# Two-layer trunk with two attention branches, convolution, gated merge and feed-forward

A Trainium2 kernel in raw Bass, and a series of changes to it. Each change is traced through the code, then its result is given.

Each of the two layers streams 140 weight units from DRAM into four `raw` slots. ScalarE and GpSimd split every unit into a `w_hi` and a `w_lo` part, two slots each, and TensorE accumulates three products per weight block (`w_hi` with the high and low activation parts, `w_lo` with the high part) in PSUM banks. VectorE evacuates the banks into rotary embedding, softmax, convolution, gating and residual sums, with ScalarE supplying copies, `Exp` and `Tanh`. Attention heads are threaded between the weight units by slot number. All ordering between engines rests on counting semaphores: a `Tally` turns a layer and an item index into the count to wait for, and `unit_steps` counts two steps per weight unit.

## The inputs

The reference program's inputs, by name, type and shape:

~~~text
x: float32 [1, 512, 1024]
mix_norm_g: float32 [2, 1024]
w_in: float32 [2, 1024, 6912]
attn_sinks: float32 [2, 8]
conv_b_w: float32 [2, 3, 512]
rel_bias: float32 [2, 8, 320]
w_o_a: float32 [2, 512, 1024]
w_o_b: float32 [2, 512, 1024]
w_o_c: float32 [2, 512, 1024]
w_out: float32 [2, 1024, 1024]
ffn_norm_g: float32 [2, 1024]
w_up: float32 [2, 1024, 5632]
ffn_conv_w: float32 [2, 3, 5632]
w_down: float32 [2, 2816, 1024]
final_norm_g: float32 [1024]
~~~

## The kernel

This version passes the check below. Parts that the changes do not touch are left out, as marked.

~~~python
from contextlib import ExitStack
import numpy as np
import concourse.bass as bass
from concourse import mybir
F32 = mybir.dt.float32
F32R = mybir.dt.float32r
ALU = mybir.AluOpType
ACT = mybir.ActivationFunctionType
P = 128
D_MODEL = 1024
SEQ = 512
DEPTH = 2
CHUNK = 64
HEAD_DIM = 64
A_Q_HEADS = 8
A_KV_HEADS = 2
B_CHANNELS = 512
C_HEADS = 8
C_REL_MAX = 256
C_REL_SIZE = CHUNK + C_REL_MAX
D_FF = 2816
TAPS = 3
ROPE_THETA = 10000.0
EPS = 1e-6
MASKED = -1e30
NO_MAX_YET = 3e38
KT = D_MODEL // P
TT = SEQ // P
HALF = P // 2
PAIRS = 4
FF_T = D_FF // P
SCALE = HEAD_DIM ** -0.5
TILES = 8
U_A = 0
U_C = U_A + 6
U_B = U_C + 12
U_MERGE = U_B + 12
U_OUT = U_MERGE + 36
U_UP = U_OUT + KT
U_DOWN = U_UP + 2 * FF_T
UNITS = U_DOWN + FF_T * KT // TILES
assert UNITS % 4 == 0 and U_OUT % 2 == 0 and U_UP % 2 == 0
RAW_SLOTS, HI_SLOTS, LO_SLOTS = 4, 2, 2
PROJ_BANKS = 3
SCORE_BANK, PT_BANK, O_BANK = 3, 5, 7
MS_BANK, RB_BANK = 5, 6
O_OUT = U_MERGE + 3 * 2 * KT
O_UP = O_OUT + KT
O_DOWN = O_UP + 2 * FF_T
OUTS = O_DOWN + KT
A_START = U_C + 1
C_START = U_MERGE + 14
PG2, PGN, PCB, PCF = 0, KT, 2 * KT, 2 * KT + 4 * TAPS
PSK = PCF + 2 * FF_T * TAPS
NPAR = PSK + A_Q_HEADS
REL_EXT = 2 * SEQ
class Tally:
    def __init__(self, sem, per_layer, credit=0):
        self.sem, self.per_layer, self.credit = sem, per_layer, credit
    def after(self, l, n):
        return l * self.per_layer + (n + (1 + self.credit))
def merge_group(u):
    g, part = divmod(u - U_MERGE, 3)
    return g // 4, g % 4, part
def unit_outs(u):
    if u < U_MERGE:
        return [u]
    g, part = divmod(u - U_MERGE, 3)
    first = U_MERGE + 4 * g
    return [[first], [first + 1], [first + 2, first + 3]][part]
def head_at(slot):
    for off, start in ((0, A_START), (8, C_START)):
        h = slot - start
        if 0 <= h < 8 + 2:
            return off, (h if h < 8 else None), (h - 1 if 0 <= h - 1 < 8 else None), (h - 2 if 0 <= h - 2 < 8 else None)
    return None
def split_head(slot):
    for off, start in ((0, A_START), (8, C_START)):
        if 0 <= slot + 1 - start < 8:
            return off, slot + 1 - start
    return None
def item(off, h, t):
    return (off + h) * TT + t
def key_tiles(off, t):
    return list(range(max(t - 1, 0), t + 1)) if off == 0 else list(range(t + 1))
def build_trunk(nc, xT, weights, g_first, params, rope, rel, outT):
    ctx = ExitStack()
    with ctx:
        def sb(name, shape, dt=F32):
            return ctx.enter_context(nc.sbuf_tensor(name, shape, dt))
        def sem(name):
            return ctx.enter_context(nc.semaphore(name))
        rel_ext_dram = nc.dram_tensor("rel_ext_dram", [DEPTH * C_HEADS, REL_EXT], F32, kind="Internal").ap()
# ... lines 94 to 122 left out
        def view(name, base, start, shape, dt=F32):
            return nc.alloc_sbuf_tensor_at(name, [P] + shape, dt, offset=base + 4 * start)
        T = SEQ
# ... lines 126 to 149 left out
        psum = ctx.enter_context(nc.psum_tensor("psum", [P, 8, SEQ], F32))
# ... lines 151 to 157 left out
        scores_done = Tally(sem("scores_done"), 16 * TT)
        probt_done = Tally(sem("probt_done"), 16 * TT)
        vt_done = Tally(sem("vt_done"), 5)
        pv_done = Tally(sem("pv_done"), 8)
        sumsq_done = Tally(sem("sumsq_done"), 2)
        rb_done = Tally(sem("rb_done"), 2)
        hi_ready = Tally(sem("hi_ready"), UNITS - 1, -1)
        xhi_ready = Tally(sem("xhi_ready"), 2 * KT)
        sq_ready = Tally(sem("sq_ready"), 2 * KT)
        rnorm_ready = Tally(sem("rnorm_ready"), 2)
        rot_done = Tally(sem("rot_done"), 5)
        v_ready = Tally(sem("v_ready"), 5)
        tapb_done = Tally(sem("tapb_done"), 4)
# ... lines 171 to 182 left out
        ms_ready = Tally(sem("ms_ready"), 2)
        par_ready = Tally(sem("par_ready"), 1)
        nsink_ready = Tally(sem("nsink_ready"), 1)
        rope_mul = Tally(sem("rope_mul"), 10)
        qk_ready = Tally(sem("qk_ready"), 5)
        convb = Tally(sem("convb"), 20)
        qk_lo_ready = Tally(sem("qk_lo_ready"), 16)
        logits_ready = Tally(sem("logits_ready"), 16 * TT)
        denom_done = Tally(sem("denom_done"), 8 * TT)
        recip_done = Tally(sem("recip_done"), 16 * TT)
        prob_ready = Tally(sem("prob_ready"), 16 * TT)
        o_lo_ready = Tally(sem("o_lo_ready"), 8)
        merged_sum = Tally(sem("merged_sum"), 2 * KT)
        mix_lo_ready = Tally(sem("mix_lo_ready"), KT)
        ff_vec = Tally(sem("ff_vec"), 7 * FF_T)
        out_ready = sem("out_ready")
        hi0_ready = Tally(sem("hi0_ready"), 1)
        lo_ready = Tally(sem("lo_ready"), UNITS, RAW_SLOTS)
        rtok_ready = Tally(sem("rtok_ready"), 2)
        def prob_t(h, kts, q, nq):
            if h % 2 == 0:
                at, first, step = prob_t_soft, 0, 3 * P
            elif kts[-1] < 2:
                at, first, step = prob_t_ybc, 0, 3 * P
            else:
                at, first, step = prob_t_soft, 13 * P - 4 * P, P
            start = first + kts[0] * step + q
            if len(kts) == 1:
                return at[:, start:start + nq]
            origin = at[:, start:start + nq]
            return bass.AP(tensor=origin.tensor, offset=origin.offset,
                           ap=[origin.ap[0], [step, len(kts)], origin.ap[1]])
        def head_rows(off, h):
            own, other = HALF * (h % 2), HALF * (1 - h % 2)
            own, other = slice(own, own + HALF), slice(other, other + HALF)
            return own, other, (qa if off == 0 else qc)[own, h // 2, :], ka[own, :] if off == 0 else kc[own, h // 2, :]
        def hi_used(l, u):
            return unit_steps.after(l, 2 * u)
        def unit_done(l, u):
            return unit_steps.after(l, 2 * u + 1)
        def wait(eng, tally, l, n):
            eng.wait_ge(tally.sem, tally.after(l, n))
        def hi_wait(eng, l, u):
            if isinstance(u, int) and u == 0:
                wait(eng, hi0_ready, l, 0)
            else:
                wait(eng, hi_ready, l, u)
        def load_x(eng, i):
            eng.dma_start(x[:, 2 * i:2 * i + 2, :], xT.rearrange("(k p) t -> p k t", p=P)[:, 2 * i:2 * i + 2, :]
                          ).then_inc(x_in[i], 16)
        block = ctx.enter_context(nc.Block())
        @block.sync
        def _(sp):
            def load_units(l, quad):
                for slot in range(RAW_SLOTS):
                    u = quad * RAW_SLOTS + slot
                    sp.wait_ge(lo_ready.sem, lo_ready.after(l, u - RAW_SLOTS))
                    if isinstance(u, int) and u == 1:
                        sp.wait_ge(x_in[2], 16)
                    sp.dma_start(raw[:, slot, :],
                                 weights[bass.ds(l * UNITS + u, 1)].rearrange("a p n -> p (a n)")
                                 ).then_inc(raw_in[slot], 16)
            def load_rope(l):
                sp.wait_ge(unit_steps.sem, unit_steps.after(l, -1))
                sp.dma_start(rope_sb[:], rope).then_inc(rope_in, 16)
            def load_bias(l):
                sp.wait_ge(rel_stored, 16)
                rows = bass.AP(tensor=rel_ext_dram.tensor, offset=0,
                               ap=[[C_HEADS * REL_EXT, DEPTH], [1, P], [REL_EXT, C_HEADS], [1, SEQ]])
                sp.dma_start(bias[:], rows[bass.ds(l, 1)].rearrange("a p h n -> (a p) h n")).then_inc(bias_in, 16)
            load_x(sp, 0)
            with sp.Fori(0, DEPTH) as l:
                load_units(l, 0)
                load_rope(l)
                with sp.Fori(1, U_B // RAW_SLOTS + 1) as q:
                    load_units(l, q)
                load_bias(l)
                with sp.Fori(U_B // RAW_SLOTS + 1, UNITS // RAW_SLOTS) as q:
                    load_units(l, q)
            for k in range(KT):
                sp.wait_ge(out_ready, k + 1)
                sp.dma_start(outT.rearrange("(k p) t -> p k t", p=P)[:, k, :],
                             x_out[:, k, :]).then_inc(out_stored, 16)
            sp.wait_ge(out_stored, 16 * KT)
        @block.gpsimd
        def _(pool):
            pool.sem_inc(lo_ready.sem, lo_ready.credit)
            nc.gpsimd.memset(ident[:], 0.0).then_inc(zeros_set, 1)
            pool.wait_ge(zeros_set, 1)
            nc.gpsimd.affine_select(out=ident[:], in_=ident[:], compare_op=ALU.not_equal, fill=1.0, base=0,
                                    pattern=[[-1, P]], channel_multiplier=1).then_inc(ident_set, 1)
            def lo_part(l, u, raw_slot):
                hi_wait(pool, l, u)
                pool.wait_ge(unit_steps.sem, unit_done(l, u - LO_SLOTS))
                slot = raw_slot % 2
                nc.gpsimd.tensor_tensor(w_lo[:, slot, :], raw[:, raw_slot, :],
                                        w_hi[:, slot, :].bitcast(F32), ALU.subtract).then_inc(lo_ready.sem, 1)
            def first_hi_part(l):
                pool.wait_ge(unit_steps.sem, hi_used(l, -HI_SLOTS))
                wait(pool, lo_ready, l, -HI_SLOTS)
                pool.wait_ge(raw_in[0], l * (16 * (UNITS // RAW_SLOTS)) + 16)
                nc.gpsimd.tensor_tensor(w_hi[:, 0, :], raw[:, 0, :],
                                        ones[:, 0:1].to_broadcast([P, TILES * P]), ALU.mult).then_inc(hi0_ready.sem, 1)
            def row_factors(l, norm):
                wait(pool, ms_ready, l, norm)
                nc.gpsimd.tensor_tensor(r_tok[:], ms[:], minus_half[:], ALU.pow).then_inc(rtok_ready.sem, 1)
            pool.wait_ge(consts_set, 1)
            with pool.Fori(0, DEPTH) as l:
                first_hi_part(l)
                lo_part(l, 0, 0)
                lo_part(l, 1, 1)
                row_factors(l, 0)
                with pool.Fori(0, (U_UP - 2) // 4) as q:
                    for j in range(2, 6):
                        lo_part(l, q * 4 + j, j % 4)
                lo_part(l, U_UP, U_UP % 4)
                lo_part(l, U_UP + 1, (U_UP + 1) % 4)
                row_factors(l, 1)
                with pool.Fori((U_UP + 2) // 4, UNITS // 4) as q:
                    for j in range(4):
                        lo_part(l, q * 4 + j, j)
            row_factors(DEPTH, 0)
        @block.scalar
        def _(act):
            def hi_part(l, u, raw_slot):
                act.wait_ge(unit_steps.sem, hi_used(l, u - HI_SLOTS))
                wait(act, lo_ready, l, u - HI_SLOTS)
                act.wait_ge(raw_in[raw_slot], l * (16 * (UNITS // 4)) + (u - raw_slot) * 4 + 16)
                nc.scalar.copy(w_hi[:, raw_slot % 2, :], raw[:, raw_slot, :]).then_inc(hi_ready.sem, 1)
            def hi_of_x(k, gain):
                nc.scalar.activation(xg_hi[:, k, :], x[:, k, :], ACT.Identity, scale=gain).then_inc(xhi_ready.sem, 1)
            def square(k):
                nc.scalar.activation(sq_sum[:] if k == 0 else tmp[k % 2][:, 2:], x[:, k, :], ACT.Square
                                     ).then_inc(sq_ready.sem, 1)
            def split_x(norm, k, gain):
                if (norm, k) == (0, KT - 1):
                    square(k)
                    hi_of_x(k, gain)
                else:
                    hi_of_x(k, gain)
                    square(k)
            def row_factor_out(l, norm):
                wait(act, rb_done, l, norm)
                nc.scalar.copy(rnorm[:], psum[:, RB_BANK, :]).then_inc(rnorm_ready.sem, 1)
            def rotate(l, u):
                wait(act, evac, l, u)
                for q in range(4):
                    r = nc.scalar.copy(wide[2 + u % 2][32 * q:32 * q + 32, :],
                                       wide[u % 2][32 * (q ^ 1):32 * (q ^ 1) + 32, :])
                r.then_inc(rot_done.sem, 1)
            def split_qk_hi(l, slot):
                if not split_head(slot):
                    return
                off, h = split_head(slot)
                own, other, q, k = head_rows(off, h)
                if h == 0:
                    if off == 0:
                        wait(act, qk_ready, l, 4)
                    else:
                        wait(act, evac, l, U_C + 7)
                if off or h > 1:
                    wait(act, scores_done, l, item(off, h, TT - 1) - 2 * TT)
                if off or h < 2:
                    nc.scalar.copy(k_twice[own, h % 2, :], k)
                    nc.scalar.copy(k_twice[other, h % 2, :], k)
                nc.scalar.copy(q_split[own, h % 2, :], q).then_inc(qk_hi_ready.sem, 1)
            def softmax_stage(l, slot):
                stages = head_at(slot)
                if not stages:
                    split_qk_hi(l, slot)
                    return
                off, h_s, h_t, h_v = stages
                if h_v is not None and h_v % 2:
                    pair = (off + h_v) // 2
                    hi = ya_hi if off == 0 else ybc_hi
                    wait(act, pv_done, l, pair)
                    nc.scalar.copy(hi[:, h_v // 2, :], psum[:, O_BANK, :]).then_inc(o_hi_ready.sem, 1)
                for t in range(TT):
                    if t == 2:
                        split_qk_hi(l, slot)
                    if h_t is not None:
                        n, kts = item(off, h_t, t), key_tiles(off, t)
                        wait(act, probt_done, l, n)
                        parts = [[k for k in kts if k < 2], [k for k in kts if k >= 2]] if h_t % 2 else [kts]
                        for part in filter(None, parts):
                            at = (part[0] - kts[0]) * P
                            src = psum[:, PT_BANK + n % 2, at:at + len(part) * P]
                            if len(part) > 1:
                                src = src.rearrange("p (k q) -> p k q", q=P)
                            m = nc.scalar.copy(prob_t(h_t, part, t * P, P), src)
                        m.then_inc(probt_ready.sem, 1)
                    if h_s is not None:
                        n, width = item(off, h_s, t), len(key_tiles(off, t)) * P
                        wait(act, logits_ready, l, n)
                        nc.scalar.activation(prob[t][:, 0:width], prob[t][:, 0:width], ACT.Exp, scale=-1.0,
                                             bias=neg_max[:, n:n + 1], accum_out=denom[:, n:n + 1]
                                             ).then_inc(exp_done.sem, 1)
                        if off == 0:
                            head = h_s // 2 + 4 * (h_s % 2)
                            nc.scalar.activation(sink_e[:, n:n + 1], neg_sink[:, head:head + 1], ACT.Exp, scale=-1.0,
                                                 bias=neg_max[:, n:n + 1]).then_inc(sink_done.sem, 1)
            act.dma_start(g0[:], g_first).then_inc(g_in, 16)
            act.dma_start(rel_tab[0:DEPTH * C_HEADS, :], rel).then_inc(rel_in, 16)
            for i in range(1, 4):
                load_x(act, i)
            act.dma_start(par_all[:], params.rearrange("l p n -> p l n")).then_inc(par_in, 16)
            act.wait_ge(g_in, 16)
            for k in range(KT):
                act.wait_ge(x_in[k // 2], 16)
                hi_of_x(k, g0[:, k:k + 1])
            act.wait_ge(rel_built, 3)
            act.dma_start(rel_ext_dram, rel_ext[0:DEPTH * C_HEADS, :]).then_inc(rel_stored, 16)
            for k in range(KT):
                if k > 2:
                    act.wait_ge(sum_step.sem, k - 2)
                square(k)
            with act.Fori(0, DEPTH) as l:
                for u in range(1, HI_SLOTS):
                    hi_part(l, u, u)
                for u in range(U_OUT):
                    hi_part(l, u + HI_SLOTS, (u + HI_SLOTS) % 4)
                    if u == 1:
                        row_factor_out(l, 0)
                        rotate(l, 0)
                    if 1 <= u < 5:
# ... lines 408 to 424 left out
                                                 ).then_inc(tapb_done.sem, 1)
                        if part == 2:
                            wait(act, convb, l, 5 * c + 3)
                            nc.scalar.copy(ybc_hi[:, c, :], wide[2 + c % 2][:]).then_inc(yb_hi_ready.sem, 1)
                    if U_MERGE <= u < U_OUT:
                        br, mp, part = merge_group(u)
                        if part < 2:
                            wait(act, evac, l, unit_outs(u)[0])
                            nc.scalar.activation(tmp[2 + part][:, 2:], tmp[part][:, 2:], ACT.Tanh, scale=0.5
                                                 ).then_inc(gate_ready.sem, 1)
                        elif br == 2:
                            for m in (2 * mp, 2 * mp + 1):
                                wait(act, merged_sum, l, KT + m)
                                nc.scalar.activation(mix_hi[:, m, :], merged[:, m, :], ACT.Identity, scale=0.5
                                                     ).then_inc(mix_hi_ready.sem, 1)
                    softmax_stage(l, u + 1)
                for k in range(KT):
                    hi_part(l, U_OUT + HI_SLOTS + k, (U_OUT + HI_SLOTS + k) % 4)
                    wait(act, evac, l, O_OUT + k)
                    split_x(1, k, par[:, PG2 + k:PG2 + k + 1])
                def up_pair(i, b, first=False):
                    for j in range(2):
                        hi_part(l, U_UP + HI_SLOTS + 2 * b + j + i * 4, (U_UP + HI_SLOTS + 2 * b + j) % 4)
                        if first and j == 0:
                            row_factor_out(l, 1)
                        wait(act, evac, l, O_UP + 2 * b + j + i * 4)
                        nc.scalar.activation(wide[2 * b + j][:], tmp[2 * b + j][:, 2:], ACT.Identity,
                                             scale=par[:, bass.ds(i * 6 + (PCF + 3 * (FF_T * j + b) + 2), 1)]
                                             ).then_inc(ff_act.sem, 1)
                    wait(act, ff_vec, l, 7 * b + 2 + i * 14)
                    nc.scalar.activation(wide[4 + b][:], wide[2 * b][:], ACT.Tanh, scale=0.5).then_inc(ff_act.sem, 1)
                    wait(act, ff_vec, l, 7 * b + 5 + i * 14)
                    nc.scalar.copy(ff_hi[:, bass.ds(i * 2 + b, 1), :].rearrange("p a t -> p (a t)"), wide[4 + b][:]
# ... lines 458 to 463 left out
                for u in range(U_DOWN, UNITS):
                    if u + HI_SLOTS < UNITS:
                        hi_part(l, u + HI_SLOTS, (u + HI_SLOTS) % 4)
                    for k in range(KT):
                        if (k * FF_T + FF_T - 1) // TILES == u - U_DOWN:
                            wait(act, evac, l, O_DOWN + k)
                            split_x(0, k, par[:, PGN + k:PGN + k + 1])
            row_factor_out(DEPTH, 0)
        @block.tensor
        def _(pe):
            pe.sem_inc(unit_steps.sem, unit_steps.credit)
            pe.wait_ge(consts_set, 1)
            pe.wait_ge(ident_set, 1)
            def weight_unit(l, u, slot, tiles, before=None, gap=None):
                hi_wait(pe, l, u)
                for i, (dst, a_hi, a_lo, first, _) in enumerate(tiles):
                    if gap and i in (0, 3, 6):
                        gap(i // 3)
                    if before:
                        before(i)
                    w = w_hi[:, slot, i * P:(i + 1) * P]
                    nc.tensor.matmul(dst, w, a_hi, start=first, stop=False)
                    m = nc.tensor.matmul(dst, w, a_lo, start=False, stop=False)
                m.then_inc(unit_steps.sem, 1)
                if gap:
                    gap(3)
                wait(pe, lo_ready, l, u)
                for i, (dst, a_hi, _, _, last) in enumerate(tiles):
                    m = nc.tensor.matmul(dst, w_lo[:, slot, i * P:(i + 1) * P], a_hi, start=False, stop=last)
                m.then_inc(unit_steps.sem, 1)
            def x_tiles(bank):
                return [(psum[:, bank, :], xg_hi[:, k, :], xg_lo[:, k, :], k == 0, k == KT - 1) for k in range(KT)]
            def x_waits(l, norm):
                def before(k):
                    wait(pe, xhi_ready, l, norm * KT + k)
                    wait(pe, xlo_ready, l, norm * KT + k)
                return before
            def sum_squares(l, norm):
                wait(pe, sum_step, l, (norm + 1) * (KT - 1) - 1)
                for t in range(TT):
                    m = nc.tensor.matmul(psum[:, MS_BANK, t:t + 1], sq_sum[:, t * P:(t + 1) * P], ones[:],
                                         start=True, stop=True)
                m.then_inc(sumsq_done.sem, 1)
            def spread_row_factors(l, norm):
                wait(pe, rtok_ready, l, norm)
                for t in range(TT):
                    m = nc.tensor.matmul(psum[:, RB_BANK, t * P:(t + 1) * P],
                                         r_tok[:, t:t + 1].to_broadcast([P, P]), ident[:], start=True, stop=True)
                m.then_inc(rb_done.sem, 1)
            def scores(l, off, h, t):
# ... lines 514 to 516 left out
                if t == 0:
                    wait(pe, qk_lo_ready, l, off + h)
                    if off and h == 0:
                        wait(pe, v_ready, l, 4)
# ... lines 521 to 542 left out
                def product(h, kt, q, nq, first, last):
                    rows = head_rows(off, h)[0]
                    v = va[:, kt, rows] if off == 0 else vc[:, kt, h * HALF:(h + 1) * HALF]
                    return nc.tensor.matmul(psum[rows, O_BANK, q:q + nq], v, prob_t(h, [kt], q, nq),
                                            start=first, stop=last)
# ... lines 548 to 585 left out
            with pe.Fori(0, DEPTH) as l:
                for u in range(U_OUT):
                    outs = unit_outs(u)
                    for o in outs:
                        pe.wait_ge(evac.sem, evac.after(l, o - (PROJ_BANKS if o >= PROJ_BANKS else PROJ_BANKS + 1)))
                    before = x_waits(l, 0) if u == 0 else None
                    if len(outs) == 1:
                        tiles = x_tiles(outs[0] % PROJ_BANKS)
                    else:
# ... lines 595 to 598 left out
                        if mp == 0:
# ... lines 600 to 602 left out
                            else:
                                wait(pe, o_hi_ready, l, 3 if br == 1 else 7)
                                wait(pe, o_lo_ready, l, 3 if br == 1 else 7)
                    weight_unit(l, u, u % 2, tiles, before, lambda gap, u=u: extra(l, u, gap))
                with pe.Fori(0, KT // 4) as i:
                    for j in range(4):
                        u = U_OUT + j
                        pe.wait_ge(evac.sem, evac.after(l, O_OUT + j - 3 + i * 4))
                        tiles = [(psum[:, j, :], mix_hi[:, k, :], mix_lo[:, k, :], k == 0, k == KT - 1)
                                 for k in range(KT)]
                        def mix_waits(k):
                            wait(pe, mix_hi_ready, l, k)
                            wait(pe, mix_lo_ready, l, k)
                        weight_unit(l, i * 4 + u, u % 2, tiles, mix_waits if j == 0 else None)
                def up_units(i, first=False):
                    for j in range(4):
                        u = U_UP + j
                        def norm_steps(gap, j=j):
                            if (j, gap) == (0, 3):
                                sum_squares(l, 1)
                            if (j, gap) == (1, 1):
                                spread_row_factors(l, 1)
                        pe.wait_ge(evac.sem, evac.after(l, O_UP + j - 4 + i * 4))
                        weight_unit(l, i * 4 + u, u % 2, x_tiles(j),
                                    x_waits(l, 1) if first and j == 0 else None, norm_steps if first else None)
                up_units(0, first=True)
                with pe.Fori(1, FF_T // 2) as i:
                    up_units(i)
                for u in range(U_DOWN, UNITS):
                    tiles = []
                    for i in range(TILES):
                        m, k = divmod((u - U_DOWN) * TILES + i, FF_T)
                        if k == 0 or i == 0:
                            wait(pe, evac, l, O_DOWN + m - 4)
                        tiles.append((psum[:, m % 4, :], ff_hi[:, k, :], ff_lo[:, k, :], k == 0, k == FF_T - 1))
                    def ff_waits(i, u=u):
                        pair = (u - U_DOWN) * TILES + i
                        if pair < FF_T:
                            wait(pe, ff_act, l, 4 * pair + 3)
                            wait(pe, ff_vec, l, 7 * pair + 6)
                    weight_unit(l, u, u % 2, tiles, ff_waits)
            sum_squares(DEPTH, 0)
            spread_row_factors(DEPTH, 0)
        @block.vector
        def _(dve):
# ... lines 648 to 657 left out
            def unit_wait(l, u):
                dve.wait_ge(unit_steps.sem, unit_done(l, u))
            def scaled(dst, bank, factor=1.0):
                return nc.vector.scalar_tensor_tensor(dst, psum[:, bank, :], factor, rnorm[:], ALU.mult, ALU.mult)
            def add_square(l, norm, k, parity):
                wait(dve, sq_ready, l, norm * KT + k)
                nc.vector.tensor_tensor(sq_sum[:], sq_sum[:], tmp[parity][:, 2:], ALU.add).then_inc(sum_step.sem, 1)
            def lo_of_x(l, norm, k, gain):
                wait(dve, xhi_ready, l, norm * KT + k)
                nc.vector.scalar_tensor_tensor(xg_lo[:, k, :], x[:, k, :], gain, xg_hi[:, k, :].bitcast(F32),
                                               ALU.mult, ALU.subtract).then_inc(xlo_ready.sem, 1)
            def mean_square(l, norm):
                wait(dve, sumsq_done, l, norm)
                nc.vector.tensor_scalar(ms[:], psum[:, MS_BANK, 0:TT], 1.0 / D_MODEL, EPS, ALU.mult, ALU.add
                                        ).then_inc(ms_ready.sem, 1)
            def rope_out(l, u):
                dst = qa[:, u, :] if u < 4 else ka[:]
                wait(dve, evac, l, u)
                nc.vector.tensor_tensor(dst, wide[u % 2][:], rope_sb[:, 0, :], ALU.mult).then_inc(rope_mul.sem, 1)
                wait(dve, rot_done, l, u)
                nc.vector.tensor_tensor(wide[2 + u % 2][:], wide[2 + u % 2][:], rope_sb[:, 1, :], ALU.mult
                                        ).then_inc(rope_mul.sem, 1)
                wait(dve, rope_mul, l, 2 * u + 1)
                nc.vector.tensor_tensor(dst, dst, wide[2 + u % 2][:], ALU.add).then_inc(qk_ready.sem, 1)
            def yb_lo(l, c):
                wait(dve, yb_hi_ready, l, c)
                nc.vector.tensor_tensor(ybc_lo[:, c, :], wide[2 + c % 2][:], ybc_hi[:, c, :].bitcast(F32),
                                        ALU.subtract).then_inc(convb.sem, 1)
            def add_to_merged(l, mp, outs):
                for b, m in enumerate((2 * mp, 2 * mp + 1)):
                    wait(dve, evac, l, outs[b])
                    nc.vector.tensor_tensor(merged[:, m, :], merged[:, m, :], tmp[b][:, 2:], ALU.add
                                            ).then_inc(merged_sum.sem, 1)
            def mix_lo_part(l, m):
                wait(dve, mix_hi_ready, l, m)
                nc.vector.scalar_tensor_tensor(mix_lo[:, m, :], merged[:, m, :], 0.5, mix_hi[:, m, :].bitcast(F32),
                                               ALU.mult, ALU.subtract).then_inc(mix_lo_ready.sem, 1)
            def normalise(l, off, h, t):
                n, width = item(off, h, t), len(key_tiles(off, t)) * P
                wait(dve, exp_done, l, n)
                if off == 0:
                    wait(dve, sink_done, l, n)
                    nc.vector.tensor_tensor(denom[:, n:n + 1], denom[:, n:n + 1], sink_e[:, n:n + 1], ALU.add
                                            ).then_inc(denom_done.sem, 1)
                    wait(dve, denom_done, l, n)
                nc.vector.reciprocal(denom[:, n:n + 1], denom[:, n:n + 1]).then_inc(recip_done.sem, 1)
                wait(dve, recip_done, l, n)
                nc.vector.tensor_scalar(prob[t][:, 0:width], prob[t][:, 0:width], denom[:, n:n + 1], None, ALU.mult
                                        ).then_inc(prob_ready.sem, 1)
            def split_qk_lo(l, slot):
                if not split_head(slot):
                    return
                off, h = split_head(slot)
                own, other, q, k = head_rows(off, h)
                wait(dve, qk_hi_ready, l, off + h)
                if off or h < 2:
                    nc.vector.tensor_tensor(k_lo[own, :], k, k_twice[own, h % 2, :].bitcast(F32), ALU.subtract)
                nc.vector.tensor_tensor(q_split[other, h % 2, :], q, q_split[own, h % 2, :].bitcast(F32), ALU.subtract
                                        ).then_inc(qk_lo_ready.sem, 1)
            def softmax_stage(l, slot):
                stages = head_at(slot)
                if not stages:
                    split_qk_lo(l, slot)
                    return
                off, h_s, h_t, h_v = stages
                if h_v is not None and h_v % 2:
                    hi, lo = (ya_hi, ya_lo) if off == 0 else (ybc_hi, ybc_lo)
                    wait(dve, o_hi_ready, l, (off + h_v) // 2)
                    nc.vector.tensor_tensor(lo[:, h_v // 2, :], psum[:, O_BANK, :],
                                            hi[:, h_v // 2, :].bitcast(F32), ALU.subtract).then_inc(o_lo_ready.sem, 1)
                if h_s is not None:
                    for t in range(TT):
                        n, kts = item(off, h_s, t), key_tiles(off, t)
                        width = len(kts) * P
                        if off == 0:
                            head = h_s // 2 + 4 * (h_s % 2)
                            add = mask_a[:, 2 * P - width:]
                            start = neg_sink[:, head:head + 1]
                            if h_s == 0 and t == 0:
                                wait(dve, nsink_ready, l, 0)
                        else:
                            add, start = bias[:, h_s, width - 1::-1], NO_MAX_YET
                        wait(dve, scores_done, l, n)
                        dve.sem_inc(scores_seen, 1)
                        nc.vector.tensor_tensor_reduce(
                            out=prob[t][:, 0:width], in0=psum[:, SCORE_BANK + n % 2, 0:width], in1=add,
                            scale=-1.0, scalar=start, op0=ALU.add, op1=ALU.min,
                            accum_out=neg_max[:, n:n + 1]).then_inc(logits_ready.sem, 1)
                        if t:
                            normalise(l, off, h_s, t - 1)
                        if t == 2:
                            split_qk_lo(l, slot)
                    normalise(l, off, h_s, TT - 1)
            def extend_bias_table():
                rows, near = DEPTH * C_HEADS, CHUNK
                far = REL_EXT - near - C_REL_SIZE
                dve.wait_ge(rel_in, 16)
                nc.vector.tensor_copy(rel_ext[0:rows, 0:near], rel_tab[0:rows, 0:1].to_broadcast([rows, near])
                                      ).then_inc(rel_built, 1)
                nc.vector.tensor_copy(rel_ext[0:rows, near:near + C_REL_SIZE], rel_tab[0:rows, :]).then_inc(rel_built, 1)
                nc.vector.tensor_copy(rel_ext[0:rows, near + C_REL_SIZE:REL_EXT],
                                      rel_tab[0:rows, C_REL_SIZE - 1:C_REL_SIZE].to_broadcast([rows, far])
                                      ).then_inc(rel_built, 1)
# ... lines 761 to 770 left out
            with dve.Fori(0, DEPTH) as l:
# ... lines 772 to 777 left out
                for u in range(U_OUT):
# ... lines 779 to 781 left out
                    if u == 0:
                        wait(dve, rnorm_ready, l, 0)
                        dve.wait_ge(rel_stored, 16)
                        dve.wait_ge(rope_in, l * 16 + 16)
                    if u < 5:
                        scaled(wide[u % 2][:], banks[0], SCALE if u < 4 else 1.0).then_inc(evac.sem, 1)
                        if u:
                            rope_out(l, u - 1)
# ... lines 790 to 846 left out
                def residual(bank, k):
                    nc.vector.tensor_tensor(x[:, k, :], x[:, k, :], psum[:, bank, :], ALU.add).then_inc(evac.sem, 1)
# ... lines 849 to 857 left out
                def up_pair(i, b, first=False):
# ... lines 859 to 864 left out
                    for tap in (1, 0):
                        for j, (src, y) in enumerate(((g_in_, yg), (v_in_, yv))):
                            if tap == 1:
                                wait(dve, ff_act, l, 4 * b + j + i * 8)
                                wait(dve, evac, l, O_UP + 2 * b + j + i * 4)
                            else:
                                wait(dve, ff_vec, l, 7 * b + j + i * 14)
                            nc.vector.scalar_tensor_tensor(
                                y[:], src[:, tap:tap + SEQ], par[:, bass.ds(i * 6 + (PCF + 3 * (FF_T * j + b) + tap), 1)],
                                y[:], ALU.mult, ALU.add).then_inc(ff_vec.sem, 1)
                    wait(dve, ff_act, l, 4 * b + 2 + i * 8)
                    wait(dve, ff_vec, l, 7 * b + 3 + i * 14)
                    nc.vector.scalar_tensor_tensor(th[:], th[:], 1.0, yg[:], ALU.add, ALU.mult).then_inc(ff_vec.sem, 1)
                    wait(dve, ff_vec, l, 7 * b + 4 + i * 14)
                    nc.vector.scalar_tensor_tensor(th[:], th[:], 0.5, yv[:], ALU.mult, ALU.mult
# ... lines 880 to 882 left out
                    nc.vector.tensor_tensor(ff_lo[:, at, :].rearrange("p a t -> p (a t)"), th[:],
                                            ff_hi[:, at, :].rearrange("p a t -> p (a t)").bitcast(F32),
                                            ALU.subtract).then_inc(ff_vec.sem, 1)
                up_pair(0, 0, first=True)
                up_pair(0, 1)
# ... lines 888 to 890 left out
                for k in range(KT):
                    unit_wait(l, U_DOWN + (k * FF_T + FF_T - 1) // TILES)
                    residual(k % 4, k)
                    def add():
                        if k > 1:
                            wait(dve, sum_step, l + 1, k - 2)
                        if k:
                            add_square(l + 1, 0, k, k % 2)
                    if k == KT - 1:
                        add()
                    lo_of_x(l + 1, 0, k, par[:, PGN + k:PGN + k + 1])
                    if k < KT - 1:
                        add()
            mean_square(DEPTH, 0)
            wait(dve, rnorm_ready, DEPTH, 0)
            for k in range(KT):
                nc.vector.scalar_tensor_tensor(x_out[:, k, :], x[:, k, :], par[:, PGN + k:PGN + k + 1], rnorm[:],
                                               ALU.mult, ALU.mult).then_inc(out_ready, 1)
def _units(w_in, w_o_a, w_o_b, w_o_c, w_out, w_up, w_down):
    heads = [h for j in range(PAIRS) for h in (j, j + A_Q_HEADS // A_KV_HEADS)]
    pair_rows = np.concatenate([np.arange(h * HEAD_DIM, (h + 1) * HEAD_DIM) for h in heads])
    stream = []
    for l in range(DEPTH):
        def tile(w, k, m):
            return w[k * P:(k + 1) * P, m * P:(m + 1) * P]
        def column(w, m):
            return [tile(w, k, m) for k in range(KT)]
        cols = np.arange(w_in.shape[2])
        at = np.cumsum([0, 512, 128, 128, 512, 512, 512, 512, 512, 512])
        cols[0:512] = pair_rows
        w = w_in[l][:, cols]
        q_a, k_a, v_a, b_b, c_b, u_b, q_c, k_c, v_c, gate = (int(c) // P for c in at)
        tiles = []
        for m in list(range(q_a, q_a + 4)) + [k_a, v_a] + list(range(q_c, q_c + 12)):
            tiles += column(w, m)
        for c in range(4):
            for m in (u_b + c, c_b + c, b_b + c):
                tiles += column(w, m)
        for branch, w_o in ((1, w_o_b[l]), (0, w_o_a[l][pair_rows]), (2, w_o_c[l])):
            for m in range(0, KT, 2):
                tiles += column(w, gate + branch * KT + m) + column(w, gate + branch * KT + m + 1)
                tiles += [tile(w_o, k, n) for n in (m, m + 1) for k in range(4)]
        for m in range(KT):
            tiles += column(w_out[l], m)
        for m in range(FF_T):
            tiles += column(w_up[l], m) + column(w_up[l], FF_T + m)
        tiles += [tile(w_down[l], k, m) for m in range(KT) for k in range(FF_T)]
        stream += tiles
    a = np.stack(stream).reshape(DEPTH * UNITS, TILES, P, P)
    return np.ascontiguousarray(a.transpose(0, 2, 1, 3)).reshape(DEPTH * UNITS, P, TILES * P)
def _by_feature(v):
    return np.moveaxis(v.reshape(v.shape[:-1] + (-1, P)), -1, 0)
def _rope_tables():
    half = HEAD_DIM // 2
    inv = np.float32(ROPE_THETA) ** (-np.arange(half, dtype=np.float32) / np.float32(half))
    angle = (np.arange(SEQ, dtype=np.float32)[None, :] * inv[:, None]).astype(np.float32)
    cos, sin = np.cos(angle), np.sin(angle)
    return np.stack([np.tile(cos, (4, 1)), np.concatenate([-sin, sin, -sin, sin])], axis=1).astype(np.float32)
def kernel(**inputs):
# ... lines 950 to 970 left out
    drams = [nc.dram_tensor(name, v.shape, mybir.dt.from_np(v.dtype), kind="ExternalInput").ap()
             for name, v in arrays.items()]
    out = nc.dram_tensor("outT", (D_MODEL, SEQ), F32, kind="ExternalOutput").ap()
# ... lines 974 to 977 left out
~~~

## The check

Each version is built for the chip and then run in the instruction-level simulator with its race detector on. The run must end, and the outputs must be finite and agree with the reference within bounds. A version can fail by a data race (a PSUM bank conflict among them), a semaphore race, a deadlock, NaN or inf, wrong values, a read of memory that it has not written, or a refusal by the build. The simulator fills memory that was never written with NaN and refuses most reads of bytes that still belong to an earlier tile.

## Change 1, to the kernel above

~~~diff
--- before.py
+++ after.py
@@ -474,23 +474,38 @@
             pe.sem_inc(unit_steps.sem, unit_steps.credit)
             pe.wait_ge(consts_set, 1)
             pe.wait_ge(ident_set, 1)
-            def weight_unit(l, u, slot, tiles, before=None, gap=None):
+            def weight_unit(l, u, slot, tiles, before=None, gap=None, late=0):
                 hi_wait(pe, l, u)
-                for i, (dst, a_hi, a_lo, first, _) in enumerate(tiles):
-                    if gap and i in (0, 3, 6):
-                        gap(i // 3)
-                    if before:
-                        before(i)
-                    w = w_hi[:, slot, i * P:(i + 1) * P]
-                    nc.tensor.matmul(dst, w, a_hi, start=first, stop=False)
-                    m = nc.tensor.matmul(dst, w, a_lo, start=False, stop=False)
-                m.then_inc(unit_steps.sem, 1)
+                m = [None] * 2
+                early, last_ones = range(TILES - late), range(TILES - late, TILES)
+                def with_w_hi(some):
+                    for i in some:
+                        dst, a_hi, a_lo, first, _ = tiles[i]
+                        if gap and i in (0, 3, 6):
+                            gap(i // 3)
+                        if before:
+                            before(i)
+                        w = w_hi[:, slot, i * P:(i + 1) * P]
+                        nc.tensor.matmul(dst, w, a_hi, start=first, stop=False)
+                        m[0] = nc.tensor.matmul(dst, w, a_lo, start=False, stop=False)
+                def with_w_lo(some):
+                    for i in some:
+                        dst, a_hi, _, _, last = tiles[i]
+                        m[1] = nc.tensor.matmul(dst, w_lo[:, slot, i * P:(i + 1) * P], a_hi, start=False, stop=last)
+                with_w_hi(early)
+                if late:
+                    wait(pe, lo_ready, l, u)
+                    with_w_lo(early)
+                    with_w_hi(last_ones)
+                m[0].then_inc(unit_steps.sem, 1)
                 if gap:
                     gap(3)
-                wait(pe, lo_ready, l, u)
-                for i, (dst, a_hi, _, _, last) in enumerate(tiles):
-                    m = nc.tensor.matmul(dst, w_lo[:, slot, i * P:(i + 1) * P], a_hi, start=False, stop=last)
-                m.then_inc(unit_steps.sem, 1)
+                if late:
+                    with_w_lo(last_ones)
+                else:
+                    wait(pe, lo_ready, l, u)
+                    with_w_lo(early)
+                m[1].then_inc(unit_steps.sem, 1)
             def x_tiles(bank):
                 return [(psum[:, bank, :], xg_hi[:, k, :], xg_lo[:, k, :], k == 0, k == KT - 1) for k in range(KT)]
             def x_waits(l, norm):
~~~

The change rewrites `weight_unit` around the helpers `with_w_hi` and `with_w_lo` and adds a parameter `late`, default 0, which holds a unit's last tiles back until the earlier tiles have used `w_lo`. Two things are to be checked: whether existing calls keep their order of matmuls, waits and `gap` calls, and whether both `unit_steps` increments sit on the last matmuls that read `w_hi` and `w_lo`.

The parameter `late` is new and the diff edits no call, so each call has `late` at 0. Then `early` is `range(8)` and `last_ones` is `range(8, 8)`, which is empty. `with_w_hi(early)` calls `gap(i // 3)` at i of 0, 3 and 6, then `before(i)`, then issues the `a_hi` and `a_lo` products. Both `if late` branches are skipped. What follows is the first increment, `gap(3)`, `wait(pe, lo_ready, l, u)`, eight `w_lo` matmuls and the second increment. The removed loops issued that same sequence, with `start=first` and `stop=last` on the same matmuls.

`m[0]` is overwritten at each block and ends as the `a_lo` product of block 7, the last reader of `w_hi[:, slot, :]`. `m[1]` ends as block 7's `w_lo` matmul. The Trainium skill's page "TensorE: Matmul & The Clock Gate" says that matmuls complete in program order, so each increment covers all earlier reads. `hi_used` gives the count for item `2 * u` and `unit_done` for `2 * u + 1`, which two increments per unit supply.

Verdict: it passes the check.

Result: the version passed the check.

## Change 2, on top of change 1

~~~diff
--- before.py
+++ after.py
@@ -40,6 +40,7 @@
 U_DOWN = U_UP + 2 * FF_T
 UNITS = U_DOWN + FF_T * KT // TILES
 assert UNITS % 4 == 0 and U_OUT % 2 == 0 and U_UP % 2 == 0
+POOL_OUT = 5
 RAW_SLOTS, HI_SLOTS, LO_SLOTS = 4, 2, 2
 PROJ_BANKS = 3
 SCORE_BANK, PT_BANK, O_BANK = 3, 5, 7
@@ -161,6 +162,7 @@
         pv_done = Tally(sem("pv_done"), 8)
         sumsq_done = Tally(sem("sumsq_done"), 2)
         rb_done = Tally(sem("rb_done"), 2)
+        x_gained = sem("x_gained")
         hi_ready = Tally(sem("hi_ready"), UNITS - 1, -1)
         xhi_ready = Tally(sem("xhi_ready"), 2 * KT)
         sq_ready = Tally(sem("sq_ready"), 2 * KT)
@@ -198,6 +200,7 @@
         out_ready = sem("out_ready")
         hi0_ready = Tally(sem("hi0_ready"), 1)
         lo_ready = Tally(sem("lo_ready"), UNITS, RAW_SLOTS)
+        out_ready_pool = sem("out_ready_pool")
         rtok_ready = Tally(sem("rtok_ready"), 2)
         def prob_t(h, kts, q, nq):
             if h % 2 == 0:
@@ -259,8 +262,11 @@
                 load_bias(l)
                 with sp.Fori(U_B // RAW_SLOTS + 1, UNITS // RAW_SLOTS) as q:
                     load_units(l, q)
-            for k in range(KT):
-                sp.wait_ge(out_ready, k + 1)
+            for k in (0, 1, 5, 2, 3, 6, 4, 7):
+                if k < POOL_OUT:
+                    sp.wait_ge(out_ready, k + 1)
+                else:
+                    sp.wait_ge(out_ready_pool, k - POOL_OUT + 1)
                 sp.dma_start(outT.rearrange("(k p) t -> p k t", p=P)[:, k, :],
                              x_out[:, k, :]).then_inc(out_stored, 16)
             sp.wait_ge(out_stored, 16 * KT)
@@ -302,6 +308,10 @@
                     for j in range(4):
                         lo_part(l, q * 4 + j, j)
             row_factors(DEPTH, 0)
+            pool.wait_ge(x_gained, KT - POOL_OUT)
+            wait(pool, rnorm_ready, DEPTH, 0)
+            for k in range(POOL_OUT, KT):
+                nc.gpsimd.tensor_tensor(x_out[:, k, :], x_out[:, k, :], rnorm[:], ALU.mult).then_inc(out_ready_pool, 1)
         @block.scalar
         def _(act):
             def hi_part(l, u, raw_slot):
@@ -468,6 +478,9 @@
                         if (k * FF_T + FF_T - 1) // TILES == u - U_DOWN:
                             wait(act, evac, l, O_DOWN + k)
                             split_x(0, k, par[:, PGN + k:PGN + k + 1])
+            for k in range(POOL_OUT, KT):
+                nc.scalar.activation(x_out[:, k, :], x[:, k, :], ACT.Identity, scale=par[:, PGN + k:PGN + k + 1]
+                                     ).then_inc(x_gained, 1)
             row_factor_out(DEPTH, 0)
         @block.tensor
         def _(pe):
@@ -628,7 +641,8 @@
                         def mix_waits(k):
                             wait(pe, mix_hi_ready, l, k)
                             wait(pe, mix_lo_ready, l, k)
-                        weight_unit(l, i * 4 + u, u % 2, tiles, mix_waits if j == 0 else None)
+                        weight_unit(l, i * 4 + u, u % 2, tiles, mix_waits if j == 0 else None,
+                                    late=2 if j == 0 else 0)
                 def up_units(i, first=False):
                     for j in range(4):
                         u = U_UP + j
~~~

The change has ScalarE write gained `x` into `x_out` blocks 5 to 7 and GpSimd multiply them by `rnorm`, reorders the output stores, and passes `late=2` for one `mix` unit in four. Two things are to be checked: whether all writers of each `x_out` block are ordered with each other and its store, and whether waiting on `lo_ready` before the last `w_hi` matmuls leaves no circular wait.

ScalarE's new loop writes `x_out` blocks 5, 6 and 7 and raises `x_gained` to 3. GpSimd waits for that 3 and for `rnorm_ready` at `DEPTH`, which is count 5, then reads and rewrites each block in place. VectorE's final loop is not in the diff: it is still `for k in range(KT)`, so it too writes blocks 5 to 7, with `x` times gain times `rnorm`, after the same `rnorm_ready` count.

For block 5, GpSimd's read and VectorE's write are therefore both released by one count, and nothing orders them after that. VectorE reports its write only through `out_ready`, on which GpSimd never waits. If VectorE writes first, the block is multiplied by `rnorm` twice. The store of block 5 waits for `out_ready_pool`, so it is unordered against VectorE's write of that block as well, but GpSimd's read precedes the increment that releases that store.

The `late` wait closes no circle: `lo_part` for mix unit 66 needs `hi_ready` of 66 and `unit_done` of 64, nothing from unit 66's matmuls. The unordered read of `x_out` block 5 is a data race.

Verdict: it fails with a data race.

Result: the version failed with a data race.

~~~text
RaceCondition: Single-core race (core 0)
READ(x_out_77) without proper synchronization with prior op WRITE(x_out_77) which is DVE instruction #1455, but this READ is only synchronized with DVE instructions through #1449.
Prior Instruction I-8890 : DVE TensorScalarPtr out=[dt.float32@x_out_77_set+2560:[[4096, 128], [1, 512]]] in=[dt.float32@x_set+2560:[[4096, 128], [1, 512]], dt.float32@par_set+13:[[168, 128], [1, 1]], dt.float32@rnorm_set:[[512, 128], [1, 512]]] op0=AluOpType.mult reverse0=False op1=AluOpType.mult reverse1=False apply_transpose=False is_tensor_scalar_addr=False is_scalar_tensor_tensor=True is_tensor_tensor_scan=False negate_second_output=False  update:S[out_ready]++1
[cut]
~~~

## Change 3, on top of change 1

This one passes the check and is taken as given; later changes start from it.

~~~diff
--- before.py
+++ after.py
@@ -40,6 +40,7 @@
 U_DOWN = U_UP + 2 * FF_T
 UNITS = U_DOWN + FF_T * KT // TILES
 assert UNITS % 4 == 0 and U_OUT % 2 == 0 and U_UP % 2 == 0
+POOL_OUT = 5
 RAW_SLOTS, HI_SLOTS, LO_SLOTS = 4, 2, 2
 PROJ_BANKS = 3
 SCORE_BANK, PT_BANK, O_BANK = 3, 5, 7
@@ -161,6 +162,7 @@
         pv_done = Tally(sem("pv_done"), 8)
         sumsq_done = Tally(sem("sumsq_done"), 2)
         rb_done = Tally(sem("rb_done"), 2)
+        x_gained = sem("x_gained")
         hi_ready = Tally(sem("hi_ready"), UNITS - 1, -1)
         xhi_ready = Tally(sem("xhi_ready"), 2 * KT)
         sq_ready = Tally(sem("sq_ready"), 2 * KT)
@@ -198,6 +200,7 @@
         out_ready = sem("out_ready")
         hi0_ready = Tally(sem("hi0_ready"), 1)
         lo_ready = Tally(sem("lo_ready"), UNITS, RAW_SLOTS)
+        out_ready_pool = sem("out_ready_pool")
         rtok_ready = Tally(sem("rtok_ready"), 2)
         def prob_t(h, kts, q, nq):
             if h % 2 == 0:
@@ -259,8 +262,11 @@
                 load_bias(l)
                 with sp.Fori(U_B // RAW_SLOTS + 1, UNITS // RAW_SLOTS) as q:
                     load_units(l, q)
-            for k in range(KT):
-                sp.wait_ge(out_ready, k + 1)
+            for k in (0, 1, 5, 2, 3, 6, 4, 7):
+                if k < POOL_OUT:
+                    sp.wait_ge(out_ready, k + 1)
+                else:
+                    sp.wait_ge(out_ready_pool, k - POOL_OUT + 1)
                 sp.dma_start(outT.rearrange("(k p) t -> p k t", p=P)[:, k, :],
                              x_out[:, k, :]).then_inc(out_stored, 16)
             sp.wait_ge(out_stored, 16 * KT)
@@ -302,6 +308,10 @@
                     for j in range(4):
                         lo_part(l, q * 4 + j, j)
             row_factors(DEPTH, 0)
+            pool.wait_ge(x_gained, KT - POOL_OUT)
+            wait(pool, rnorm_ready, DEPTH, 0)
+            for k in range(POOL_OUT, KT):
+                nc.gpsimd.tensor_tensor(x_out[:, k, :], x_out[:, k, :], rnorm[:], ALU.mult).then_inc(out_ready_pool, 1)
         @block.scalar
         def _(act):
             def hi_part(l, u, raw_slot):
@@ -468,6 +478,9 @@
                         if (k * FF_T + FF_T - 1) // TILES == u - U_DOWN:
                             wait(act, evac, l, O_DOWN + k)
                             split_x(0, k, par[:, PGN + k:PGN + k + 1])
+            for k in range(POOL_OUT, KT):
+                nc.scalar.activation(x_out[:, k, :], x[:, k, :], ACT.Identity, scale=par[:, PGN + k:PGN + k + 1]
+                                     ).then_inc(x_gained, 1)
             row_factor_out(DEPTH, 0)
         @block.tensor
         def _(pe):
@@ -628,7 +641,8 @@
                         def mix_waits(k):
                             wait(pe, mix_hi_ready, l, k)
                             wait(pe, mix_lo_ready, l, k)
-                        weight_unit(l, i * 4 + u, u % 2, tiles, mix_waits if j == 0 else None)
+                        weight_unit(l, i * 4 + u, u % 2, tiles, mix_waits if j == 0 else None,
+                                    late=2 if j == 0 else 0)
                 def up_units(i, first=False):
                     for j in range(4):
                         u = U_UP + j
@@ -918,7 +932,7 @@
                         add()
             mean_square(DEPTH, 0)
             wait(dve, rnorm_ready, DEPTH, 0)
-            for k in range(KT):
+            for k in range(POOL_OUT):
                 nc.vector.scalar_tensor_tensor(x_out[:, k, :], x[:, k, :], par[:, PGN + k:PGN + k + 1], rnorm[:],
                                                ALU.mult, ALU.mult).then_inc(out_ready, 1)
 def _units(w_in, w_o_a, w_o_b, w_o_c, w_out, w_up, w_down):
~~~

## Change 4, on top of change 3

~~~diff
--- before.py
+++ after.py
@@ -188,7 +188,6 @@
         rope_mul = Tally(sem("rope_mul"), 10)
         qk_ready = Tally(sem("qk_ready"), 5)
         convb = Tally(sem("convb"), 20)
-        qk_lo_ready = Tally(sem("qk_lo_ready"), 16)
         logits_ready = Tally(sem("logits_ready"), 16 * TT)
         denom_done = Tally(sem("denom_done"), 8 * TT)
         recip_done = Tally(sem("recip_done"), 16 * TT)
@@ -200,6 +199,7 @@
         out_ready = sem("out_ready")
         hi0_ready = Tally(sem("hi0_ready"), 1)
         lo_ready = Tally(sem("lo_ready"), UNITS, RAW_SLOTS)
+        qk_lo_ready = Tally(sem("qk_lo_ready"), 16)
         out_ready_pool = sem("out_ready_pool")
         rtok_ready = Tally(sem("rtok_ready"), 2)
         def prob_t(h, kts, q, nq):
@@ -289,6 +289,16 @@
                 pool.wait_ge(raw_in[0], l * (16 * (UNITS // RAW_SLOTS)) + 16)
                 nc.gpsimd.tensor_tensor(w_hi[:, 0, :], raw[:, 0, :],
                                         ones[:, 0:1].to_broadcast([P, TILES * P]), ALU.mult).then_inc(hi0_ready.sem, 1)
+            def split_qk_lo(l, slot):
+                if not split_head(slot):
+                    return
+                off, h = split_head(slot)
+                own, other, q, k = head_rows(off, h)
+                wait(pool, qk_hi_ready, l, off + h)
+                if off or h < 2:
+                    nc.gpsimd.tensor_tensor(k_lo[own, :], k, k_twice[own, h % 2, :].bitcast(F32), ALU.subtract)
+                nc.gpsimd.tensor_tensor(q_split[other, h % 2, :], q, q_split[own, h % 2, :].bitcast(F32), ALU.subtract
+                                        ).then_inc(qk_lo_ready.sem, 1)
             def row_factors(l, norm):
                 wait(pool, ms_ready, l, norm)
                 nc.gpsimd.tensor_tensor(r_tok[:], ms[:], minus_half[:], ALU.pow).then_inc(rtok_ready.sem, 1)
@@ -298,9 +308,9 @@
                 lo_part(l, 0, 0)
                 lo_part(l, 1, 1)
                 row_factors(l, 0)
-                with pool.Fori(0, (U_UP - 2) // 4) as q:
-                    for j in range(2, 6):
-                        lo_part(l, q * 4 + j, j % 4)
+                for u in range(2, U_UP):
+                    lo_part(l, u, u % 4)
+                    split_qk_lo(l, u - 1)
                 lo_part(l, U_UP, U_UP % 4)
                 lo_part(l, U_UP + 1, (U_UP + 1) % 4)
                 row_factors(l, 1)
@@ -733,20 +743,9 @@
                 wait(dve, recip_done, l, n)
                 nc.vector.tensor_scalar(prob[t][:, 0:width], prob[t][:, 0:width], denom[:, n:n + 1], None, ALU.mult
                                         ).then_inc(prob_ready.sem, 1)
-            def split_qk_lo(l, slot):
-                if not split_head(slot):
-                    return
-                off, h = split_head(slot)
-                own, other, q, k = head_rows(off, h)
-                wait(dve, qk_hi_ready, l, off + h)
-                if off or h < 2:
-                    nc.vector.tensor_tensor(k_lo[own, :], k, k_twice[own, h % 2, :].bitcast(F32), ALU.subtract)
-                nc.vector.tensor_tensor(q_split[other, h % 2, :], q, q_split[own, h % 2, :].bitcast(F32), ALU.subtract
-                                        ).then_inc(qk_lo_ready.sem, 1)
             def softmax_stage(l, slot):
                 stages = head_at(slot)
                 if not stages:
-                    split_qk_lo(l, slot)
                     return
                 off, h_s, h_t, h_v = stages
                 if h_v is not None and h_v % 2:
@@ -774,8 +773,6 @@
                             accum_out=neg_max[:, n:n + 1]).then_inc(logits_ready.sem, 1)
                         if t:
                             normalise(l, off, h_s, t - 1)
-                        if t == 2:
-                            split_qk_lo(l, slot)
                     normalise(l, off, h_s, TT - 1)
             def extend_bias_table():
                 rows, near = DEPTH * C_HEADS, CHUNK
~~~

The change moves `split_qk_lo` from VectorE to GpSimd, which now runs it after `lo_part` in an unrolled loop over units 2 to `U_UP - 1`. Two things are to be checked: whether GpSimd's wait on `qk_hi_ready` at each slot closes no cycle through `lo_ready`, and whether `k_lo`, `q_split` and the query and key buffers stay ordered against the other engines that access them.

`A_START` is 7, so `split_head(6)` gives head 0, and GpSimd reaches it at `u` of 7, after `lo_part(l, 7, 3)`. For this head ScalarE raises `qk_hi_ready` after `hi_part` of unit 7, which needs `lo_ready` of unit 5, and after `qk_ready` item 4. Neither needs GpSimd to get past the split, so no circle closes here.

Head 0 has `own` as rows 0 to 63 and `other` as rows 64 to 127. The subtraction into `q_split[other, h % 2, :]` reads rows 0 to 63 and writes rows 64 to 127, so core 0 carries its rows into partitions 64 to 79, which belong to core 4. The `lo_part` ahead of the split writes all 128 partitions of `w_lo`, core 4 covering 64 to 79.

The Trainium skill's "GPSIMD Engine Reference" says that consecutive Pool instructions are no barrier between the cores. `lo_part` of unit 7 waited for `unit_done` of unit 5, which covers the `w_lo` writes up to unit 5 and none later, and `qk_hi_ready` adds nothing about unit 7. Two cores can be writing one group of partitions at once, an unordered access that the race detector refuses.

Verdict: it fails with a data race.

Result: the version failed with a data race.

~~~text
RaceCondition: Serialization hazard (Pool instruction with Q7 core 4 writing SBUF partitions 64-79 then Pool instruction with Q7 core 0 writing SBUF partitions 64-79): the earlier instruction is Pool instruction #18 and engine Pool is only synchronized with Pool instructions through #16 when the current instruction issues; two Q7 cores both reading, or both writing, the same 16 SBUF partitions at the same time can corrupt data and hang the Pool engine (seen on trn2 hardware). Make the Pool engine wait for the earlier instruction's completion before it issues the current one.
Earlier instruction:
[cut]
~~~

## Change 5, on top of change 3

~~~diff
--- before.py
+++ after.py
@@ -40,8 +40,9 @@
 U_DOWN = U_UP + 2 * FF_T
 UNITS = U_DOWN + FF_T * KT // TILES
 assert UNITS % 4 == 0 and U_OUT % 2 == 0 and U_UP % 2 == 0
+RAW_SLOTS, HI_SLOTS, LO_SLOTS = 4, 2, 2
+FIRST_HI = HI_SLOTS
 POOL_OUT = 5
-RAW_SLOTS, HI_SLOTS, LO_SLOTS = 4, 2, 2
 PROJ_BANKS = 3
 SCORE_BANK, PT_BANK, O_BANK = 3, 5, 7
 MS_BANK, RB_BANK = 5, 6
@@ -163,7 +164,7 @@
         sumsq_done = Tally(sem("sumsq_done"), 2)
         rb_done = Tally(sem("rb_done"), 2)
         x_gained = sem("x_gained")
-        hi_ready = Tally(sem("hi_ready"), UNITS - 1, -1)
+        hi_ready = Tally(sem("hi_ready"), UNITS - FIRST_HI, -FIRST_HI)
         xhi_ready = Tally(sem("xhi_ready"), 2 * KT)
         sq_ready = Tally(sem("sq_ready"), 2 * KT)
         rnorm_ready = Tally(sem("rnorm_ready"), 2)
@@ -198,7 +199,7 @@
         mix_lo_ready = Tally(sem("mix_lo_ready"), KT)
         ff_vec = Tally(sem("ff_vec"), 7 * FF_T)
         out_ready = sem("out_ready")
-        hi0_ready = Tally(sem("hi0_ready"), 1)
+        first_hi_ready = Tally(sem("first_hi_ready"), FIRST_HI)
         lo_ready = Tally(sem("lo_ready"), UNITS, RAW_SLOTS)
         out_ready_pool = sem("out_ready_pool")
         rtok_ready = Tally(sem("rtok_ready"), 2)
@@ -226,8 +227,8 @@
         def wait(eng, tally, l, n):
             eng.wait_ge(tally.sem, tally.after(l, n))
         def hi_wait(eng, l, u):
-            if isinstance(u, int) and u == 0:
-                wait(eng, hi0_ready, l, 0)
+            if isinstance(u, int) and u < FIRST_HI:
+                wait(eng, first_hi_ready, l, u)
             else:
                 wait(eng, hi_ready, l, u)
         def load_x(eng, i):
@@ -283,20 +284,20 @@
                 slot = raw_slot % 2
                 nc.gpsimd.tensor_tensor(w_lo[:, slot, :], raw[:, raw_slot, :],
                                         w_hi[:, slot, :].bitcast(F32), ALU.subtract).then_inc(lo_ready.sem, 1)
-            def first_hi_part(l):
-                pool.wait_ge(unit_steps.sem, hi_used(l, -HI_SLOTS))
-                wait(pool, lo_ready, l, -HI_SLOTS)
-                pool.wait_ge(raw_in[0], l * (16 * (UNITS // RAW_SLOTS)) + 16)
-                nc.gpsimd.tensor_tensor(w_hi[:, 0, :], raw[:, 0, :],
-                                        ones[:, 0:1].to_broadcast([P, TILES * P]), ALU.mult).then_inc(hi0_ready.sem, 1)
+            def first_hi_part(l, u):
+                pool.wait_ge(unit_steps.sem, hi_used(l, u - HI_SLOTS))
+                wait(pool, lo_ready, l, u - HI_SLOTS)
+                pool.wait_ge(raw_in[u], l * (16 * (UNITS // RAW_SLOTS)) + 16)
+                nc.gpsimd.tensor_tensor(w_hi[:, u, :], raw[:, u, :], ones[:, 0:1].to_broadcast([P, TILES * P]),
+                                        ALU.mult).then_inc(first_hi_ready.sem, 1)
             def row_factors(l, norm):
                 wait(pool, ms_ready, l, norm)
                 nc.gpsimd.tensor_tensor(r_tok[:], ms[:], minus_half[:], ALU.pow).then_inc(rtok_ready.sem, 1)
             pool.wait_ge(consts_set, 1)
             with pool.Fori(0, DEPTH) as l:
-                first_hi_part(l)
-                lo_part(l, 0, 0)
-                lo_part(l, 1, 1)
+                for u in range(FIRST_HI):
+                    first_hi_part(l, u)
+                    lo_part(l, u, u)
                 row_factors(l, 0)
                 with pool.Fori(0, (U_UP - 2) // 4) as q:
                     for j in range(2, 6):
@@ -356,9 +357,16 @@
                     nc.scalar.copy(k_twice[own, h % 2, :], k)
                     nc.scalar.copy(k_twice[other, h % 2, :], k)
                 nc.scalar.copy(q_split[own, h % 2, :], q).then_inc(qk_hi_ready.sem, 1)
-            def softmax_stage(l, slot):
+            def gate(l, u):
+                part = merge_group(u)[2]
+                wait(act, evac, l, unit_outs(u)[0])
+                nc.scalar.activation(tmp[2 + part][:, 2:], tmp[part][:, 2:], ACT.Tanh, scale=0.5
+                                     ).then_inc(gate_ready.sem, 1)
+            def softmax_stage(l, slot, gate_of):
                 stages = head_at(slot)
                 if not stages:
+                    if gate_of is not None:
+                        gate(l, gate_of)
                     split_qk_hi(l, slot)
                     return
                 off, h_s, h_t, h_v = stages
@@ -438,16 +446,12 @@
                             nc.scalar.copy(ybc_hi[:, c, :], wide[2 + c % 2][:]).then_inc(yb_hi_ready.sem, 1)
                     if U_MERGE <= u < U_OUT:
                         br, mp, part = merge_group(u)
-                        if part < 2:
-                            wait(act, evac, l, unit_outs(u)[0])
-                            nc.scalar.activation(tmp[2 + part][:, 2:], tmp[part][:, 2:], ACT.Tanh, scale=0.5
-                                                 ).then_inc(gate_ready.sem, 1)
-                        elif br == 2:
+                        if part == 2 and br == 2:
                             for m in (2 * mp, 2 * mp + 1):
                                 wait(act, merged_sum, l, KT + m)
                                 nc.scalar.activation(mix_hi[:, m, :], merged[:, m, :], ACT.Identity, scale=0.5
                                                      ).then_inc(mix_hi_ready.sem, 1)
-                    softmax_stage(l, u + 1)
+                    softmax_stage(l, u + 1, gate_of=u if U_MERGE <= u and merge_group(u)[2] < 2 else None)
                 for k in range(KT):
                     hi_part(l, U_OUT + HI_SLOTS + k, (U_OUT + HI_SLOTS + k) % 4)
                     wait(act, evac, l, O_OUT + k)
~~~

The change has GpSimd make the `w_hi` parts of units 0 and 1, counted by `first_hi_ready`, and moves ScalarE's gate activation into `softmax_stage`. Two things are to be checked: whether each `w_hi` part has one producer and `hi_ready` gets `UNITS - FIRST_HI` increments a layer, and whether every path through `softmax_stage` with a `gate_of` unit issues its `gate` and raises `gate_ready`.

`FIRST_HI` is 2, so GpSimd writes `w_hi` slots 0 and 1 from `raw` slots 0 and 1. ScalarE's layer loop still opens with `for u in range(1, HI_SLOTS)` and `hi_part(l, u, u)`, which the diff does not touch. Unit 1 therefore has two producers, and `hi_ready` gets 139 increments a layer against a tally of 138.

SP loads unit 5 into `raw` slot 1 once `lo_ready` reaches item 1, count 6 in the first layer: the credit of 4 and `lo_part` of units 0 and 1. In the version it starts from, `lo_part(l, 1, 1)` waited for ScalarE's `hi_ready`, so that read of `raw` slot 1 was over. Now it waits for `first_hi_ready`, raised by GpSimd itself. ScalarE's `hi_part` waits for `raw_in[1]` at 16, its other two waits being for an earlier unit, and SP's next write into the slot waits for nothing from ScalarE. Read and overwrite are unordered.

The double write of `w_hi` slot 1 is also a fault, but that instruction reads `raw` before writing. Later, seven units from 43 to 52 find `head_at` set and never call `gate`. The read of `raw` races first.

Verdict: it fails with a data race.

Result: the version failed with a data race.

~~~text
RaceCondition: Single-core race (core 0)
READ(raw) without proper synchronization with prior op WRITE(raw) that updates raw_in1 to 32, but this READ only waited on raw_in1 >= 16. The prior op is SDMA packets on HWDGE queue of SP (qSPDynamicHW) engines 0,1,2,3,4,5,6,7,8,9,10,11,12,13,14,15 (#7 on engine 0).
Prior Instruction I-158 :  SP DMACopy out=[dt.float32@raw_set+1024:[[4096, 128], [1, 1024]], R64[SP_bcreg0_lo:SP_bcreg0_hi]] in=[dt.float32@weights_set:R[SP_tmp_156][[1024, 128], [1, 1024]], R64[SP_bcreg0_lo:SP_bcreg0_hi]] queue=qSPDynamicHW mode=Copy oob_is_err=True cce_op=AluOpType.bypass single_packet=False ant_dge_precooked=True  update:S[raw_in1]+=16
[cut]
~~~
